# A change to a kernel

A Trainium2 kernel in Tile for eight cores. Each change is traced through the code before it is run; then its result is given, and at the end why.

## The inputs

From the reference program:

~~~python
D_MODEL = 1024
BATCH = 1
SEQ = 512
DEPTH = 1
GRID_W = 64
CTX_LEN = 256
N_HEADS = 8
N_KV_HEADS = 2
HEAD_DIM = 128
ROPE_THETA = 10000.0
Q_BLOCK = 128
CONV_DIM = 512
CONV_WIDTH = 31
FFN_DIM = 2816
FFN_CONV_WIDTH = 3
EPS = 1e-6
Q_DIM = N_HEADS * HEAD_DIM
KV_DIM = N_KV_HEADS * HEAD_DIM
IN_DIM = Q_DIM + 2 * KV_DIM + 2 * CONV_DIM + 2 * D_MODEL
SPLITS = (Q_DIM, Q_DIM + KV_DIM, Q_DIM + 2 * KV_DIM, Q_DIM + 2 * KV_DIM + 2 * CONV_DIM)
kernel_name = 'hybrid_gqa_conformer_convglu_dit_block'
_drawn_inputs = setup_float32
def setup_float32(seed: int = 0) -> dict:
    key = jax.random.key(0)
    ks = jax.random.split(key, 24)
    def nrm(k, shape, scale):
        return jax.random.normal(k, shape, jnp.float32) * scale
    return {
        'x': nrm(ks[0], (BATCH, SEQ, D_MODEL), 1.0),
        'c': nrm(ks[1], (BATCH, D_MODEL), 1.0),
        'ctx': nrm(ks[2], (BATCH, CTX_LEN, D_MODEL), 1.0),
        'c_ctx': nrm(ks[3], (D_MODEL,), 1.0),
        'w_mod': nrm(ks[4], (DEPTH, D_MODEL, 6 * D_MODEL), 0.5 * D_MODEL ** -0.5),
        'b_mod': nrm(ks[5], (DEPTH, 6 * D_MODEL), 0.02),
        'norm1_g': 1.0 + nrm(ks[6], (DEPTH, D_MODEL), 0.02),
        'w_in': nrm(ks[7], (DEPTH, D_MODEL, IN_DIM), D_MODEL ** -0.5),
        'q_norm_g': 1.0 + nrm(ks[8], (DEPTH, HEAD_DIM), 0.02),
        'k_norm_g': 1.0 + nrm(ks[9], (DEPTH, HEAD_DIM), 0.02),
        'w_attn_out': nrm(ks[10], (DEPTH, Q_DIM, D_MODEL), Q_DIM ** -0.5),
        'conv_dw_w': nrm(ks[11], (DEPTH, CONV_WIDTH, CONV_DIM), CONV_WIDTH ** -0.5),
        'conv_dw_b': nrm(ks[12], (DEPTH, CONV_DIM), 0.02),
        'conv_ln_g': 1.0 + nrm(ks[13], (DEPTH, CONV_DIM), 0.02),
        'conv_ln_b': nrm(ks[14], (DEPTH, CONV_DIM), 0.02),
        'w_conv_out': nrm(ks[15], (DEPTH, CONV_DIM, D_MODEL), CONV_DIM ** -0.5),
        'w_out': nrm(ks[16], (DEPTH, D_MODEL, D_MODEL), D_MODEL ** -0.5),
        'norm2_g': 1.0 + nrm(ks[17], (DEPTH, D_MODEL), 0.02),
        'w_up': nrm(ks[18], (DEPTH, D_MODEL, 2 * FFN_DIM), D_MODEL ** -0.5),
        'ffn_dw_w': nrm(ks[19], (DEPTH, FFN_CONV_WIDTH, FFN_DIM), FFN_CONV_WIDTH ** -0.5),
        'ffn_dw_b': nrm(ks[20], (DEPTH, FFN_DIM), 0.02),
        'w_down': nrm(ks[21], (DEPTH, FFN_DIM, D_MODEL), FFN_DIM ** -0.5),
        'final_g': 1.0 + nrm(ks[22], (D_MODEL,), 0.02),
    }
def setup_float32(seed=0):
    import zlib
    import numpy as np
    out = dict(_drawn_inputs(seed))
    spreads = {}
    factors = {'ctx': 8.0,
     'c_ctx': 3.155,
     'b_mod': 2.851,
     'norm1_g': 8.0,
     'q_norm_g': 8.0,
     'k_norm_g': 8.0,
     'conv_dw_b': 22.758,
     'conv_ln_g': 34.018,
     'conv_ln_b': 35.22,
     'norm2_g': 8.0,
     'ffn_dw_b': 23.725,
     'final_g': 8.132}
    for name, (base, spread) in spreads.items():
        noise = np.random.default_rng([zlib.crc32(name.encode()), seed]).standard_normal(out[name].shape)
        drawn = base * np.exp(spread * noise) if base else spread * noise
        out[name] = __import__('jax').numpy.asarray(drawn.astype(out[name].dtype))
    for name, factor in factors.items():
        out[name] = (out[name] * factor).astype(out[name].dtype)
    return out
def setup_inputs():
    return {k: jnp.asarray(v).astype(jnp.bfloat16) for k, v in setup_float32(0).items()}
~~~

## The kernel

This version passes the check below. Parts that the changes do not touch are left out, as marked.

~~~python
from contextlib import ExitStack
import ml_dtypes
import numpy as np
import concourse.bass as bass
from concourse import mybir
F32 = mybir.dt.float32
BF = mybir.dt.bfloat16
H16 = mybir.dt.float16
ACT = mybir.ActivationFunctionType
ALU = mybir.AluOpType
AX = mybir.AxisListType
EPS = 1e-6
GROUPS = [list(range(8))]
ALL = ("core_a", "core_b", "hbm")
def input_shard_spec():
    return {
        "x": (None, ALL, None),
        "ctx": (None, ALL, None),
        "c": (None, ALL),
        "c_ctx": (ALL,),
        "w_mod": (None, ALL, None),
        "conv_dw_w": (None, None, ALL),
# ... lines 23 to 26 left out
    }
def rope_tables():
    inv = 10000.0 ** (-np.arange(0, 64, 2, dtype=np.float64) / 64)
    t = np.arange(512)
    ang = np.concatenate([(t // 64)[:, None] * inv, (t % 64)[:, None] * inv], axis=1)
    ang = np.repeat(ang, 2, axis=1).T
    return np.cos(ang), np.sin(ang)
def kernel(tc, ins, outs):
    nc = tc.nc
    sp, act, dve, pool, pe = nc.sync, nc.scalar, nc.vector, nc.gpsimd, nc.tensor
# ... lines 37 to 49 left out
    c16 = nc.inline_tensor(np.concatenate([perm, eye, cos, sin], 1).astype(np.float16), name="c16")
# ... lines 51 to 53 left out
    pid = sp.partition_id()
    SC = 128.0 ** -0.5
    NC = [128, 128, 96]
    def bc(ap, axis, shape):
        return ap.unsqueeze(axis).broadcast_to(shape)
    with tc.sbuf_pool(name="sb", bufs=1) as sb:
        TAGS = {}
# ... lines 61 to 70 left out
        def T(shape, dt, name):
            if name in TAGS:
                return sb.tile(shape, dt, name=name, tag=TAGS[name][0], bufs=TAGS[name][1])
            return sb.tile(shape, dt, name=name)
        cur = [None, None]
        def P(shape, name, dt=F32, tag=None):
            tag = tag or cur[1][0]
            return cur[0].tile(shape, dt, name=name, tag=tag, bufs=dict(cur[1][1])[tag])
        w_in, w_mod = ins["w_in"][0], ins["w_mod"][0]
        xc = T([96, 1024], BF, "xc")
        cc2 = T([128, 2], BF, "cc2")
        wm = T([128, 6144], BF, "wm")
        prm = T([128, 256], H16, "prm")
        csq = T([128, 2, 512], H16, "csq")
        CBF = T([128, 448], BF, "CBF")
        csk = T([128, 2, 64], H16, "csk")
        wkv = T([128, 2, 8, 256], BF, "wkv")
        wq = T([128, 8, 128], BF, "wq")
        wug = T([128, 8, 384], BF, "wug")
        wao = T([128, 8, 1024], BF, "wao")
        wco = T([128, 4, 1024], BF, "wco")
        wo = T([128, 8, 1024], BF, "wo")
        wua = T([128, 8, 352], BF, "wua")
        wub = T([128, 8, 352], BF, "wub")
        fgb = T([128, 256], BF, "fgb")
        va = T([48, 128], BF, "va")
        va2 = T([18, 128], BF, "va2")
        wrm = T([128, 512], BF, "wrm")
        vb = T([64, 128], BF, "vb")
        vb2 = T([64, 128], BF, "vb2")
        ones = T([128, 128], BF, "ones")
# ... lines 102 to 107 left out
        sp.dma_start(out=xc[0:64, :], in_=ins["x"][0])
        pool.dma_start(out=CBF[:, 0:128], in_=cbf[:, 0:128])
        sp.dma_start(out=wm[:, 0:1024], in_=w_mod[:, 0:1024])
        sp.dma_start(out=wm[:, 1024:2048], in_=w_mod[:, 1024:2048])
        sp.dma_start(out=xc[64:96, :], in_=ins["ctx"][0])
# ... lines 113 to 115 left out
        pool.dma_start(out=va2[16:17, :], in_=ins["k_norm_g"][:, :])
        pool.dma_start(out=va2[17:18, :], in_=ins["q_norm_g"][:, :])
        def wslice(c0, n):
            return w_in[:, bass.ds(pid * n + c0, n)].rearrange("(k p) n -> p k n", p=128)
        w_kv = w_in[:, 1024:1536].rearrange("(k p) (v n) -> p v k n", p=128, v=2)
        for k in range(0, 8, 4):
            sp.dma_start(out=wkv[:, 0, k:k + 4, :], in_=w_kv[:, 0, k:k + 4, :])
        sp.dma_start(out=prm[:], in_=c16[:, 0:256])
        sp.dma_start(out=csk[:], in_=c16[:, 256:1280].rearrange("p (w t) -> p w t", w=2)[:, :, bass.ds(pid * 64, 64)])
        identb, id2h = CBF[:, 0:128], CBF[:, 128:192]
# ... lines 126 to 130 left out
        epsb = T([128, 1], F32, "epsb")
# ... lines 132 to 141 left out
        vr = T([128, 6, 128], BF, "vr")
        hr = T([128, 8, 8, 64], H16, "hr")
        cr = T([128, 4, 8 * 8], BF, "cr")
# ... lines 145 to 148 left out
        hm = h2r[:].bitcast(H16).rearrange("p r k t -> p (r k t)").rearrange("p (k t) -> p k t", k=8)
        ro = h2r[:].rearrange("p r k t -> p (r k t)").rearrange("p (w r f) -> p w r f", w=2, r=8)
        Pe = hr[:].rearrange("p r k t -> p (r k t)")[:, 0:3072].rearrange("p (i s) -> p i s", i=4)
        recvs = [mr, mr2, krx, krc, vr, hr, cr, gr, ar, h2r]
        with ExitStack() as stack, tc.manual_schedule(), tc.collective(replica_groups=GROUPS, shared_outs=[t[:] for t in recvs], sems=18) as cc:
            sems = iter(cc.sems)
            def exch(pairs, acq):
                s = next(sems)
                tot = 0
                for o, i, pat, kind in pairs:
                    kw = {kind: pat}
                    if "p j)" in pat:
                        kw["sizes"] = {"p": 16}
                    elif "(p j)" in pat:
                        kw["sizes"] = {"p": 16}
                    elif "(S q)" in pat:
                        kw["sizes"] = {"q": 16}
                    tot += cc.remote_dma_broadcast_einops(o, i, remote_sem=s, **kw)
                cc.wait_inc(s, tot, acquire=acq)
            def rsqrt(out, in_, tmp, scale, parts=128):
                act.activation(tmp, in_, ACT.Ln, bias=epsb[0:parts], scale=scale)
                act.activation(out, tmp, ACT.Exp, scale=-0.5)
            def pools(tags):
                if cur[0] is not None:
                    stack.close()
                cur[0] = stack.enter_context(tc.psum_pool(name="ps%d" % len(used), bufs=1))
                used.append(1)
                cur[1] = (tags[0][0], tags)
            used = []
            pools([("ps", 7), ("W", 1)])
            W = P([128, 512], "W", F32, "W")
            def warm(n, out=None):
                out = W[:] if out is None else out
                for _ in range(n):
                    pe.matmul(out, lhsT=ones[:], rhs=wrm[:, 0:out.shape[-1]], start=True, stop=True, skip_group_check=True)
            warm(15)
            vap = P([128, 48], "vap", BF)
            pe.transpose(vap[:], va[:], identb[0:48, 0:48])
            V = T([128, 48], F32, "V")
            dve.tensor_copy(V[:], vap[:])
# ... lines 189 to 208 left out
            mp = P([128, 16, 2], "mp")
# ... lines 210 to 212 left out
            dve.scalar_tensor_tensor(ms[:].rearrange("p (n v) -> p n v", v=2), bc(V[:, 0:16], 2, [128, 16, 2]), 0.125, mp[:], ALU.mult, ALU.add)
            exch([(mr[:], ms[:], "R p c -> S p R c", "repeat")], [mr[:]])
            dve.memset(wq[0:1, 0, 0:1], 0.0)
            for k in range(0, 8, 4):
                sp.dma_start(out=wq[:, k:k + 4, :], in_=wslice(0, 128)[:, k:k + 4, :])
            sp.dma_start(out=vb[11:42, 0:64], in_=ins["conv_dw_w"][0])
            sp.dma_start(out=vb[10:41, 64:128], in_=ins["conv_dw_w"][0])
            hp = []
            xn = T([128, 8, 64], H16, "xn")
            for q in range(2):
                t = P([128, 4, 96], "hp%d" % q)
# ... lines 224 to 231 left out
            va2p = P([128, 18], "va2p", BF)
            pe.transpose(va2p[:], va2[:], identb[0:18, 0:18])
            V2 = T([128, 18], F32, "V2")
            dve.tensor_copy(V2[:], va2p[:])
            warm(6)
            dve.memset(wkv[0:1, 1, 0, 0:1], 0.0)
            for k in range(0, 8, 4):
                sp.dma_start(out=wkv[:, 1, k:k + 4, :], in_=w_kv[:, 1, k:k + 4, :])
# ... lines 240 to 249 left out
            lnv = lambda n: ins[n][0].rearrange("(P j) -> j P", j=4)
            pool.dma_start(out=vb2[0:4, :], in_=lnv("conv_ln_g"))
            pool.dma_start(out=vb2[4:8, :], in_=lnv("conv_ln_b"))
            pool.dma_start(out=vb2[43:49, :], in_=ins["ffn_dw_w"][0, :, 0:256].rearrange("t (c p) -> c t p", c=2))
            pool.dma_start(out=vb2[49:52, 0:96], in_=ins["ffn_dw_w"][0, :, 256:352])
            pool.dma_start(out=vb2[52:54, :], in_=ins["ffn_dw_b"][0, 0:256].rearrange("(c p) -> c p", c=2))
            pool.dma_start(out=vb2[54:55, 0:96], in_=ins["ffn_dw_b"][:, 256:352])
# ... lines 257 to 261 left out
            def slab(dst, src, k):
                if k % 2 == 0 and dst is wao:
                    sp.dma_start(out=dst[:, k, :], in_=src[128 * k:128 * k + 128, :])
                else:
                    for e in range(2):
                        sp.dma_start(out=dst[:, k, 512 * e:512 * e + 512], in_=src[128 * k:128 * k + 128, 512 * e:512 * e + 512])
            for k in range(8):
                slab(wao, ins["w_attn_out"][0], k)
            for k in range(8):
                slab(wo, ins["w_out"][0], k)
            w_up = ins["w_up"][0]
            for k in range(0, 8, 2):
                for w, c0 in ((wua, 0), (wub, 2816)):
                    src = w_up[:, bass.ds(pid * 352 + c0, 352)].rearrange("(k p) n -> p k n", p=128)
                    sp.dma_start(out=w[:, k:k + 2, :], in_=src[:, k:k + 2, :])
# ... lines 277 to 287 left out
            for q in range(2):
# ... lines 289 to 296 left out
                for k in range(4):
                    act.activation(hT[:, 4 * q + k, 64:96], hp[q][:, k, 64:96], ACT.Identity,
                                   bias=msum[:, 4 * q + k, 1:2], scale=gs[:, 4 * q + k, 1:2])
            def modh(k, on_act=False):
                o, i = hm[:, k, :].rearrange("p (r t) -> p r t", r=8), hr[:, :, k, :]
                if on_act:
                    act.activation(o, i, ACT.Identity, bias=msum[:, k, 0:1], scale=gs[:, k, 0:1])
                else:
                    dve.tensor_scalar(o, i, gs[:, k, 0:1], msum[:, k, 0:1], ALU.mult, ALU.add)
            xtp = P([128, 8, 64], "xtp", BF)
            for k in range(8):
                pe.transpose(xtp[:, k, :], xc[0:64, 128 * k:128 * k + 128], identb[0:64, 0:64])
            kp = P([128, 2, 96], "kp")
# ... lines 310 to 316 left out
            act.copy(kf[:], kp[:])
# ... lines 318 to 324 left out
            vbp = P([128, 64], "vbp", BF)
            pe.transpose(vbp[:], vb[:], identb[0:64, 0:64])
            VB = T([128, 64], F32, "VB")
            act.copy(VB[:, 0:43], vbp[:, 0:43])
            D = T([128, 34, 64], BF, "D")
            ksp = P([128, 2, 96], "ksp")
            pe.matmul(ksp[:], lhsT=ones[:], rhs=ksq[:], start=True, stop=True)
            rop = P([128, 2, 64], "rop")
            pe.matmul(rop[:], lhsT=permk[:], rhs=kf[:, :, 0:64], start=True, stop=True)
            kl = T([128, 2, 96], F32, "kl")
            krs = T([128, 2, 96], F32, "krs")
            rsqrt(krs[:], ksp[:], kl[:], 1.0 / 128)
            act.copy(xT[:], xtp[:])
            act.activation(kg[:], kf[:, :, 64:96], ACT.Identity, scale=V2[:, 16:17])
            qp = P([128, 512], "qp")
            for k in range(8):
                pe.matmul(qp[:], lhsT=wq[:, k, :], rhs=hm[:, k, :], start=k == 0, stop=k == 7)
# ... lines 342 to 345 left out
            dve.tensor_tensor(kt2[:], rop[:], bc(csk[:, 1, :], 1, [128, 2, 64]), ALU.mult)
# ... lines 347 to 353 left out
            pool.tensor_tensor(D[:], bc(id2h, 1, [128, 34, 64]), bc(VB[:, 9:43], 2, [128, 34, 64]), ALU.mult)
            qsq = T([128, 512], BF, "qsq")
# ... lines 356 to 360 left out
            act.copy(qf[:], qp[:])
            dve.tensor_tensor(qsq[:], qf[:], qf[:], ALU.mult)
            vp = P([96, 256], "vp")
            for k in range(8):
                pe.matmul(vp[:], lhsT=hT[:, k, :], rhs=wkv[:, 1, k, :], start=k == 0, stop=k == 7)
            qro = P([128, 512], "qro")
            pe.matmul(qro[:], lhsT=permq[:], rhs=qf[:], start=True, stop=True)
            qsp = P([128, 512], "qsp")
            pe.matmul(qsp[:], lhsT=ones[:], rhs=qsq[:], start=True, stop=True)
            vd = T([96, 8, 128], BF, "vd")
            for h in range(2):
                act.copy(vd[:, 4 * h:4 * h + 4, :], bc(vp[:, 128 * h:128 * h + 128], 1, [96, 4, 128]))
            lnS = T([128, 1], F32, "lnS")
            dve.memset(lnS[:], float(np.log(SC)))
            act.activation(ql[:], qsp[:], ACT.Ln, bias=epsb[:], scale=1.0 / 128)
            act.activation(ql[:], ql[:], ACT.Exp, bias=lnS[:], scale=-0.5)
            dve.scalar_tensor_tensor(qt1[:], qf[:], V2[:, 17:18], csq[:, 0, :], ALU.mult, ALU.mult)
            dve.tensor_tensor(qt2[:], qro[:], csq[:, 1, :], ALU.mult)
            exch([(vr[:, 0:4, :], vd[0:64], "R (p j) S f -> S (R p) j f", "rearrange"),
                  (vr[:, 4:6, :], vd[64:96], "R (p j) S f -> S (R p) j f", "rearrange")], [vr[:]])
            pools([("S", 1), ("TX", 1), ("G0", 1), ("G1", 1), ("FB", 1)])
            up_ = P([128, 512], "up_", F32, "FB")
            bp_, ap_ = up_[:, 0:256], up_[:, 256:512]
            def ugen():
                for dst, c0 in ((bp_, 64), (ap_, 0)):
                    for k in range(8):
                        for e in range(2):
                            pe.matmul(dst[64 * e:64 * e + 64, :], lhsT=wug[:, k, c0:c0 + 64],
                                      rhs=hm[:, k, e::2], start=k == 0, stop=k == 7, skip_group_check=True)
                        yield
            gp = [P([128, 512], "gp0", F32, "G0"), P([128, 512], "gp1", F32, "G1")]
            def gmm():
                for w in range(2):
                    for k in range(8):
                        pe.matmul(gp[w][:], lhsT=wug[:, k, 128 + 128 * w:256 + 128 * w], rhs=hm[:, k, :], start=k == 0, stop=k == 7)
                        yield
            def step(g, n):
                for _ in range(n):
                    next(g, None)
# ... lines 400 to 407 left out
            SS = P([128, 1536], "SS", F32, "S")
            TX = P([128, 1024], "TX", F32, "TX")
            txv = TX[:, 0:768].rearrange("p (j q) -> p j q", j=6)
            ot = TX[:, 768:896]
            spare = TX[:, 896:1024]
            qi = [slice(128 * i, 128 * i + 128) for i in range(4)]
            xo = [0, 256]
            def S_(i):
                o = 768 * (i % 2)
                b = i % 2
                pe.matmul(SS[:, o + xo[b]:o + xo[b] + 512], lhsT=qT[:, qi[i]], rhs=kxf, start=True, stop=True, skip_group_check=True)
                c0 = o + (512 if b == 0 else 0)
                pe.matmul(SS[:, c0:c0 + 256], lhsT=qT[:, qi[i]], rhs=kcf, start=True, stop=True, skip_group_check=True)
            def M_(i):
                sv = SS[:, 768 * (i % 2):768 * (i % 2) + 768]
                dve.tensor_reduce(nm[:, i:i + 1], sv, AX.X, ALU.max, negate=True)
                act.activation(Pe[:, i, :], sv, ACT.Exp, bias=nm[:, i:i + 1], accum_out=sm[:, i:i + 1])
            def R_(i):
                dve.reciprocal(sm[:, i:i + 1], sm[:, i:i + 1])
                dve.tensor_scalar(dg[:, i, :], id16, sm[:, i:i + 1], None, ALU.mult)
            def X_(i):
                b = i % 2
                for j in range(6):
                    c0 = 512 if b == 0 else 0
                    src = Pe[:, i, xo[b] + j:xo[b] + 512:4] if j < 4 else Pe[:, i, c0 + j - 4:c0 + 256:2]
                    pe.matmul(txv[:, j, :], lhsT=src, rhs=dg[:, i, :], start=True, stop=True, skip_group_check=True)
            def C_(i):
                (dve.tensor_copy if i == 3 else act.copy)(pt[:, :, qi[i]], txv)
            def V_(i):
                for j in range(6):
                    pe.matmul(ot, lhsT=vr[:, j, :], rhs=pt[:, j, qi[i]], start=j == 0, stop=j == 5, skip_group_check=True)
                dve.tensor_copy(ao[:, qi[i]], ot)
# ... lines 440 to 442 left out
            dve.tensor_scalar(us[:], bp_, -40.0, None, ALU.max)
            act.activation(ub[:], us[:], ACT.Exp, scale=-1.0)
            act.activation(us[:], ub[:], ACT.Ln, bias=1.0)
            act.activation(ub[:], us[:], ACT.Exp, scale=-1.0)
            dve.tensor_tensor(qt2[:], qt1[:], qt2[:], ALU.add)
            dve.tensor_tensor(qT[:], qt2[:], ql[:], ALU.mult)
# ... lines 449 to 455 left out
            step(gg_, 3)
            cvp = P([128, 256], "cvp", F32, "FB")
            for d in range(17):
                pe.matmul(cvp[:], lhsT=D[:, 2 * d:2 * d + 2, :], rhs=hpad[:, d:d + 256], start=d == 0, stop=d == 16)
                if d == 8:
# ... lines 461 to 464 left out
            act.activation(cv[:, 1::2], cvp[0:64, :], ACT.Identity, bias=VB[0:64, 8:9])
            act.activation(cv[:, 0::2], cvp[64:128, :], ACT.Identity, bias=VB[64:128, 8:9])
            exch([(cr[:], cv[:].rearrange("c (s t) -> c s t", s=8), "R (p j) S t -> S (R p) j t", "rearrange")], [cr[:]])
# ... lines 468 to 471 left out
            X_(1)
            C_(1)
            S_(3)
            step(gg_, 2)
# ... lines 476 to 478 left out
            dve.tensor_copy(VB2[:], vbp2[:])
            VBh = T([128, 8], F32, "VBh")
            pool.tensor_scalar(VBh[:], VB2[:, 0:8], 0.5, None, ALU.mult)
# ... lines 482 to 484 left out
            mnp = P([128, 64], "mnp", F32, "FB")
# ... lines 486 to 495 left out
            step(gg_, 3)
# ... lines 497 to 504 left out
            X_(3)
# ... lines 506 to 513 left out
            step(gg_, 3)
# ... lines 515 to 522 left out
            step(gg_, 16)
            ge = T([128, 2, 512], H16, "ge")
            act.activation(ge[:, 0, :], gp[0][:], ACT.Tanh, scale=0.5)
            act.activation(ge[:, 1, :], gp[1][:], ACT.Tanh, scale=0.5)
# ... lines 527 to 533 left out
            pools([("ps", 6), ("FA", 1), ("FB", 1)])
            H = [slice(0, 4), slice(4, 8)]
# ... lines 536 to 623 left out
            hh = T([128, 3, 512], BF, "hh")
            def upmm(i, e):
                w, c = up[i]
                n = NC[c]
                for k in range(4 * e, 4 * e + 4):
                    pe.matmul(upt[i][0:n, :], lhsT=w[:, k, 128 * c:128 * c + n], rhs=h2r[:, :, k, :], start=k == 0, stop=k == 7)
            def glu(c, gg):
                n = NC[c]
                tok = lambda ap: ap.rearrange("p (s j q) -> p s j q", s=8, j=4)
                if c < 2:
                    dve.tensor_tensor(hh[0:n, c, :].rearrange("p (j s q) -> p s j q", s=8, j=4), tok(upt[2 * c + 1][0:n, :]), tok(gg[0:n, :]), ALU.mult)
                    return
                for j in range(4):
                    dve.tensor_tensor(hh[0:n, c, 128 * j:128 * j + 128].rearrange("p (s q) -> p s q", s=8),
                                      tok(upt[2 * c + 1][0:n, :])[:, :, j, :], tok(gg[0:n, :])[:, :, j, :], ALU.mult)
            def dconv(c):
                a = upt[2 * c]
                w0, w1, w2 = (VB2[:, 43 + 3 * c + t:44 + 3 * c + t] for t in range(3))
                t = T([128, 512], F32, "ct%d" % c)
                act.activation(t[:], a[:], ACT.Identity, bias=VB2[:, 52 + c:53 + c], scale=w1)
                dve.scalar_tensor_tensor(t[:, 1:512], a[:, 0:511], w0, t[:, 1:512], ALU.mult, ALU.add)
                dve.scalar_tensor_tensor(t[:, 0:511], a[:, 1:512], w2, t[:, 0:511], ALU.mult, ALU.add)
                return t
# ... lines 647 to 669 left out
            def down(j, cs_):
                for e in range(2):
                    if (j, e) not in dn:
                        dn[j, e] = P([128, 512], "dn%d%d" % (j, e))
                    for c in cs_:
                        n = NC[c]
                        pe.matmul(dn[j, e][:], lhsT=hh[0:n, c, 128 * j:128 * j + 128],
                                  rhs=wd[0:n, c, 512 * e:512 * e + 512], start=c == 0, stop=c == 2)
            def send(j):
                yo = T([128, 1024], BF, "yo%d" % j)
                for e in range(2):
                    he = slice(512 * e, 512 * e + 512)
                    dve.tensor_tensor(yo[:, he], dn[j, e][:], g2b[:, he], ALU.mult)
                    if j == 3:
                        exch([(yr[:, j, he], yo[:, he], "R (S q) f -> S (R q) f", "rearrange")], [yr[:, j, he]])
                if j < 3:
                    exch([(yr[:, j, :], yo[:], "R (S q) f -> S (R q) f", "rearrange")], [yr[:, j, :]])
            def reduce_(j):
                w = j // 2
                for h in range(4):
                    pe.matmul(Fp[w][32 * h:32 * h + 32, :], lhsT=selb[:, j, :], rhs=yr[:, j, 256 * h:256 * h + 256],
                              tile_position=(0, 32 * h), start=False, stop=j % 2 == 1, skip_group_check=True)
# ... lines 692 to 695 left out
            def final(w):
                fj, res = T([128, 256], BF, "fj%d" % w), T([128, 256], BF, "res%d" % w)
                act.activation(fj[:], Fp[w][:], ACT.Square, accum_out=fs[:, w:w + 1])
                ftp = P([128, 2], "ftp")
                pe.matmul(ftp[:, 0:1], lhsT=quad32[:], rhs=fs[:, w:w + 1], start=True, stop=True)
                rsqrt(fr[:, w:w + 1], ftp[:, 0:1], fs[:, w:w + 1], 1.0 / 1024)
                dve.scalar_tensor_tensor(res[:], Fp[w][:], fr[:, w:w + 1], fgb[:], ALU.mult, ALU.mult)
                exch([(ro[:, w, :, :], res[:], "R p f -> S p R f", "repeat")], [ro[:, w, :, :]])
            def store(w):
                for h in range(4):
                    (act if h % 2 and w else sp).dma_start(out=ov[w, h], in_=ro[32 * h:32 * h + 32, w, :, :])
# ... lines 707 to 726 left out
~~~

## The check

Each version is built for the chip and then run in the instruction-level simulator with its race detector on. The run must end, and the outputs must be finite and agree with the reference within bounds. A version can fail by a data race, a semaphore race, a deadlock, NaN or inf, wrong values, a read of memory that it has not written, or a refusal by the build. The simulator fills memory that was never written with NaN and refuses most reads of bytes that still belong to an earlier tile. Tile gives a tile its slot at its first write; tiles of one tag take their slots in the order in which the code first writes them, while other ready work may be reordered; a deadlock over slots is found when the kernel is built.

## Change 1, to the kernel above

~~~diff
--- before.py
+++ after.py
@@ -107,20 +107,19 @@
         pool.dma_start(out=cc2[:, 1:2], in_=ins["c_ctx"][:].unsqueeze(1))
         sp.dma_start(out=xc[0:64, :], in_=ins["x"][0])
         pool.dma_start(out=CBF[:, 0:128], in_=cbf[:, 0:128])
-        sp.dma_start(out=wm[:, 0:1024], in_=w_mod[:, 0:1024])
-        sp.dma_start(out=wm[:, 1024:2048], in_=w_mod[:, 1024:2048])
+        sp.dma_start(out=wm[:, 0:2048], in_=w_mod[:, 0:2048])
         sp.dma_start(out=xc[64:96, :], in_=ins["ctx"][0])
         act.dma_start(out=va[0:48, :], in_=ins["b_mod"][0].rearrange("(r p) -> r p", p=128))
         act.dma_start(out=va2[0:8, :], in_=ins["norm1_g"][0].rearrange("(r p) -> r p", p=128))
         act.dma_start(out=va2[8:16, :], in_=ins["norm2_g"][0].rearrange("(r p) -> r p", p=128))
+        act.dma_start(out=prm[:], in_=c16[:, 0:256])
         pool.dma_start(out=va2[16:17, :], in_=ins["k_norm_g"][:, :])
         pool.dma_start(out=va2[17:18, :], in_=ins["q_norm_g"][:, :])
         def wslice(c0, n):
             return w_in[:, bass.ds(pid * n + c0, n)].rearrange("(k p) n -> p k n", p=128)
         w_kv = w_in[:, 1024:1536].rearrange("(k p) (v n) -> p v k n", p=128, v=2)
-        for k in range(0, 8, 4):
-            sp.dma_start(out=wkv[:, 0, k:k + 4, :], in_=w_kv[:, 0, k:k + 4, :])
-        sp.dma_start(out=prm[:], in_=c16[:, 0:256])
+        sp.dma_start(out=wkv[:, 0, :, :], in_=w_kv[:, 0, :, :])
+        sp.dma_start(out=wq[:], in_=wslice(0, 128))
         sp.dma_start(out=csk[:], in_=c16[:, 256:1280].rearrange("p (w t) -> p w t", w=2)[:, :, bass.ds(pid * 64, 64)])
         identb, id2h = CBF[:, 0:128], CBF[:, 128:192]
         selb = CBF[:, 192:320].rearrange("p (j m) -> p j m", j=4)
@@ -168,24 +167,17 @@
             def rsqrt(out, in_, tmp, scale, parts=128):
                 act.activation(tmp, in_, ACT.Ln, bias=epsb[0:parts], scale=scale)
                 act.activation(out, tmp, ACT.Exp, scale=-0.5)
-            def pools(tags):
-                if cur[0] is not None:
-                    stack.close()
-                cur[0] = stack.enter_context(tc.psum_pool(name="ps%d" % len(used), bufs=1))
-                used.append(1)
-                cur[1] = (tags[0][0], tags)
-            used = []
-            pools([("ps", 7), ("W", 1)])
-            W = P([128, 512], "W", F32, "W")
+            cur[0] = stack.enter_context(tc.psum_pool(name="psA", bufs=1))
+            cur[1] = ("s2", [("s2", 2), ("TX", 1), ("OT", 1), ("FB", 1)])
+            PA, PB = P([128, 1024], "PA"), P([128, 1024], "PB")
+            PT = P([128, 1024], "PT", F32, "TX")
+            PO = P([128, 512], "PO", F32, "OT")
+            W = P([128, 512], "W", F32, "FB")
             def warm(n, out=None):
                 out = W[:] if out is None else out
                 for _ in range(n):
                     pe.matmul(out, lhsT=ones[:], rhs=wrm[:, 0:out.shape[-1]], start=True, stop=True, skip_group_check=True)
-            warm(15)
-            vap = P([128, 48], "vap", BF)
-            pe.transpose(vap[:], va[:], identb[0:48, 0:48])
-            V = T([128, 48], F32, "V")
-            dve.tensor_copy(V[:], vap[:])
+            warm(13)
             cs = T([128, 2], H16, "cs")
             ce = T([128, 2], F32, "ce")
             cl = T([128, 2], F32, "cl")
@@ -206,21 +198,20 @@
             dl = T([96, 96], BF, "dl")
             dve.tensor_scalar(dh[:], identb[0:96, 0:96], rs[:], None, ALU.mult)
             dve.scalar_tensor_tensor(dl[:], identb[0:96, 0:96], rs[:], dh[:], ALU.mult, ALU.subtract)
-            mp = P([128, 16, 2], "mp")
+            vap = PT[:, 0:24].bitcast(BF)
+            pe.transpose(vap, va[:], identb[0:48, 0:48])
+            V = T([128, 48], F32, "V")
+            dve.tensor_copy(V[:], vap)
+            mp = PA[:, 0:32].rearrange("p (n v) -> p n v", v=2)
             for n in range(16):
                 pe.matmul(mp[:, n, :], lhsT=wm[:, 128 * n:128 * n + 128], rhs=cs[:], start=True, stop=True)
             ms = T([128, 32], F32, "ms")
-            dve.scalar_tensor_tensor(ms[:].rearrange("p (n v) -> p n v", v=2), bc(V[:, 0:16], 2, [128, 16, 2]), 0.125, mp[:], ALU.mult, ALU.add)
+            dve.scalar_tensor_tensor(ms[:].rearrange("p (n v) -> p n v", v=2), bc(V[:, 0:16], 2, [128, 16, 2]), 0.125, mp, ALU.mult, ALU.add)
             exch([(mr[:], ms[:], "R p c -> S p R c", "repeat")], [mr[:]])
-            dve.memset(wq[0:1, 0, 0:1], 0.0)
-            for k in range(0, 8, 4):
-                sp.dma_start(out=wq[:, k:k + 4, :], in_=wslice(0, 128)[:, k:k + 4, :])
-            sp.dma_start(out=vb[11:42, 0:64], in_=ins["conv_dw_w"][0])
-            sp.dma_start(out=vb[10:41, 64:128], in_=ins["conv_dw_w"][0])
             hp = []
             xn = T([128, 8, 64], H16, "xn")
             for q in range(2):
-                t = P([128, 4, 96], "hp%d" % q)
+                t = (PA[:, 512:896] if q == 0 else PB[:, 0:384]).rearrange("p (k t) -> p k t", k=4)
                 hp.append(t)
                 for k in range(4):
                     xk = xc[:, 512 * q + 128 * k:512 * q + 128 * k + 128]
@@ -229,14 +220,18 @@
                 sl = slice(4 * q, 4 * q + 4)
                 act.copy(xn[:, sl, :], t[:, :, 0:64])
                 exch([(hr[:, :, sl, :], xn[:, sl, :], "R p k t -> S p R k t", "repeat")], [hr[:, :, sl, :]])
-            va2p = P([128, 18], "va2p", BF)
-            pe.transpose(va2p[:], va2[:], identb[0:18, 0:18])
+            va2p = PT[:, 32:41].bitcast(BF)
+            pe.transpose(va2p, va2[:], identb[0:18, 0:18])
             V2 = T([128, 18], F32, "V2")
-            dve.tensor_copy(V2[:], va2p[:])
-            warm(6)
+            dve.tensor_copy(V2[:], va2p)
+            xtp = PT[:, 512:768].bitcast(BF).rearrange("p (k t) -> p k t", k=8)
+            for k in range(8):
+                pe.transpose(xtp[:, k, :], xc[0:64, 128 * k:128 * k + 128], identb[0:64, 0:64])
+            warm(4)
             dve.memset(wkv[0:1, 1, 0, 0:1], 0.0)
-            for k in range(0, 8, 4):
-                sp.dma_start(out=wkv[:, 1, k:k + 4, :], in_=w_kv[:, 1, k:k + 4, :])
+            sp.dma_start(out=vb[11:42, 0:64], in_=ins["conv_dw_w"][0])
+            sp.dma_start(out=vb[10:41, 64:128], in_=ins["conv_dw_w"][0])
+            sp.dma_start(out=wkv[:, 1, :, :], in_=w_kv[:, 1, :, :])
             sp.dma_start(out=vb[8:9, 0:64], in_=ins["conv_dw_b"][:, :])
             sp.dma_start(out=vb[8:9, 64:128], in_=ins["conv_dw_b"][:, :])
             sp.dma_start(out=CBF[:, 128:448], in_=cbf[:, 128:448])
@@ -247,33 +242,11 @@
             for w in range(2):
                 for k in range(0, 8, 2):
                     sp.dma_start(out=wug[:, k:k + 2, 128 + 128 * w:256 + 128 * w], in_=wslice(2560 + 1024 * w, 128)[:, k:k + 2, :])
-            lnv = lambda n: ins[n][0].rearrange("(P j) -> j P", j=4)
-            pool.dma_start(out=vb2[0:4, :], in_=lnv("conv_ln_g"))
-            pool.dma_start(out=vb2[4:8, :], in_=lnv("conv_ln_b"))
-            pool.dma_start(out=vb2[43:49, :], in_=ins["ffn_dw_w"][0, :, 0:256].rearrange("t (c p) -> c t p", c=2))
-            pool.dma_start(out=vb2[49:52, 0:96], in_=ins["ffn_dw_w"][0, :, 256:352])
-            pool.dma_start(out=vb2[52:54, :], in_=ins["ffn_dw_b"][0, 0:256].rearrange("(c p) -> c p", c=2))
-            pool.dma_start(out=vb2[54:55, 0:96], in_=ins["ffn_dw_b"][:, 256:352])
             w_co = ins["w_conv_out"][0].rearrange("(P j) n -> P j n", j=4)
             for c0 in range(2048, 6144, 512):
                 sp.dma_start(out=wm[:, c0:c0 + 512], in_=w_mod[:, c0:c0 + 512])
             for j in range(4):
                 sp.dma_start(out=wco[:, j, :], in_=w_co[:, j, :])
-            def slab(dst, src, k):
-                if k % 2 == 0 and dst is wao:
-                    sp.dma_start(out=dst[:, k, :], in_=src[128 * k:128 * k + 128, :])
-                else:
-                    for e in range(2):
-                        sp.dma_start(out=dst[:, k, 512 * e:512 * e + 512], in_=src[128 * k:128 * k + 128, 512 * e:512 * e + 512])
-            for k in range(8):
-                slab(wao, ins["w_attn_out"][0], k)
-            for k in range(8):
-                slab(wo, ins["w_out"][0], k)
-            w_up = ins["w_up"][0]
-            for k in range(0, 8, 2):
-                for w, c0 in ((wua, 0), (wub, 2816)):
-                    src = w_up[:, bass.ds(pid * 352 + c0, 352)].rearrange("(k p) n -> p k n", p=128)
-                    sp.dma_start(out=w[:, k:k + 2, :], in_=src[:, k:k + 2, :])
             permk = T([128, 128], H16, "permk")
             permq = T([128, 128], H16, "permq")
             pool.tensor_scalar(permk[:], perm16, V2[:, 16:17], None, ALU.mult)
@@ -303,10 +276,7 @@
                     act.activation(o, i, ACT.Identity, bias=msum[:, k, 0:1], scale=gs[:, k, 0:1])
                 else:
                     dve.tensor_scalar(o, i, gs[:, k, 0:1], msum[:, k, 0:1], ALU.mult, ALU.add)
-            xtp = P([128, 8, 64], "xtp", BF)
-            for k in range(8):
-                pe.transpose(xtp[:, k, :], xc[0:64, 128 * k:128 * k + 128], identb[0:64, 0:64])
-            kp = P([128, 2, 96], "kp")
+            kp = PO[:, 0:192].rearrange("p (h t) -> p h t", h=2)
             for k in range(8):
                 for h in range(2):
                     pe.matmul(kp[:, h, :], lhsT=wkv[:, 0, k, 128 * h:128 * h + 128], rhs=hT[:, k, :], start=k == 0 and h == 0, stop=k == 7, skip_group_check=True)
@@ -314,7 +284,7 @@
             kg = T([128, 2, 32], F32, "kg")
             ksq = T([128, 2, 96], BF, "ksq")
             modh(3, True)
-            act.copy(kf[:], kp[:])
+            act.copy(kf[:], kp)
             for k in range(3):
                 modh(k)
             dve.tensor_tensor(ksq[:], kf[:], kf[:], ALU.mult)
@@ -322,28 +292,26 @@
                 modh(k)
             modh(7, True)
             xT = T([128, 8, 64], BF, "xT")
-            vbp = P([128, 64], "vbp", BF)
-            pe.transpose(vbp[:], vb[:], identb[0:64, 0:64])
-            VB = T([128, 64], F32, "VB")
-            act.copy(VB[:, 0:43], vbp[:, 0:43])
-            D = T([128, 34, 64], BF, "D")
-            ksp = P([128, 2, 96], "ksp")
-            pe.matmul(ksp[:], lhsT=ones[:], rhs=ksq[:], start=True, stop=True)
-            rop = P([128, 2, 64], "rop")
-            pe.matmul(rop[:], lhsT=permk[:], rhs=kf[:, :, 0:64], start=True, stop=True)
+            ksp = PA[:, 0:192].rearrange("p (h t) -> p h t", h=2)
+            pe.matmul(ksp, lhsT=ones[:], rhs=ksq[:], start=True, stop=True)
+            rop = PT[:, 128:256].rearrange("p (h t) -> p h t", h=2)
+            pe.matmul(rop, lhsT=permk[:], rhs=kf[:, :, 0:64], start=True, stop=True)
             kl = T([128, 2, 96], F32, "kl")
             krs = T([128, 2, 96], F32, "krs")
-            rsqrt(krs[:], ksp[:], kl[:], 1.0 / 128)
-            act.copy(xT[:], xtp[:])
+            rsqrt(krs[:], ksp, kl[:], 1.0 / 128)
             act.activation(kg[:], kf[:, :, 64:96], ACT.Identity, scale=V2[:, 16:17])
-            qp = P([128, 512], "qp")
+            qp = PB[:, 512:1024]
             for k in range(8):
-                pe.matmul(qp[:], lhsT=wq[:, k, :], rhs=hm[:, k, :], start=k == 0, stop=k == 7)
+                pe.matmul(qp, lhsT=wq[:, k, :], rhs=hm[:, k, :], start=k == 0, stop=k == 7)
+            vbp = PT[:, 64:96].bitcast(BF)
+            pe.transpose(vbp, vb[:], identb[0:64, 0:64])
+            VB = T([128, 64], F32, "VB")
+            D = T([128, 34, 64], BF, "D")
             kd = T([128, 8, 96], H16, "kd")
             kt1 = T([128, 2, 64], F32, "kt1")
             kt2 = T([128, 2, 64], F32, "kt2")
             dve.tensor_tensor(kt1[:], kf[:, :, 0:64], bc(csk[:, 0, :], 1, [128, 2, 64]), ALU.mult)
-            dve.tensor_tensor(kt2[:], rop[:], bc(csk[:, 1, :], 1, [128, 2, 64]), ALU.mult)
+            dve.tensor_tensor(kt2[:], rop, bc(csk[:, 1, :], 1, [128, 2, 64]), ALU.mult)
             dve.tensor_tensor(kt1[:], kt1[:], kt2[:], ALU.add)
             for h in range(2):
                 g = slice(4 * h, 4 * h + 4)
@@ -351,34 +319,36 @@
                 pool.tensor_tensor(kd[:, g, 64:96], bc(kg[:, h, :], 1, [128, 4, 32]), bc(krs[:, h, 64:96], 1, [128, 4, 32]), ALU.mult)
             exch([(krx[:], kd[:, :, 0:64], "R p S t -> S p R t", "rearrange"),
                   (krc[:], kd[:, :, 64:96], "R p S t -> S p R t", "rearrange")], [krx[:], krc[:]])
-            pool.tensor_tensor(D[:], bc(id2h, 1, [128, 34, 64]), bc(VB[:, 9:43], 2, [128, 34, 64]), ALU.mult)
             qsq = T([128, 512], BF, "qsq")
             qf = T([128, 512], H16, "qf")
             qt1 = T([128, 512], F32, "qt1")
             qt2 = T([128, 512], F32, "qt2")
             qT = T([128, 512], H16, "qT")
             ql = T([128, 512], F32, "ql")
-            act.copy(qf[:], qp[:])
+            act.copy(qf[:], qp)
+            act.copy(VB[:, 0:43], vbp[:, 0:43])
+            pool.tensor_tensor(D[:], bc(id2h, 1, [128, 34, 64]), bc(VB[:, 9:43], 2, [128, 34, 64]), ALU.mult)
+            lnv = lambda n: ins[n][0].rearrange("(P j) -> j P", j=4)
+            pool.dma_start(out=vb2[0:4, :], in_=lnv("conv_ln_g"))
+            pool.dma_start(out=vb2[4:8, :], in_=lnv("conv_ln_b"))
+            pool.dma_start(out=vb2[43:49, :], in_=ins["ffn_dw_w"][0, :, 0:256].rearrange("t (c p) -> c t p", c=2))
+            pool.dma_start(out=vb2[49:52, 0:96], in_=ins["ffn_dw_w"][0, :, 256:352])
+            pool.dma_start(out=vb2[52:54, :], in_=ins["ffn_dw_b"][0, 0:256].rearrange("(c p) -> c p", c=2))
+            pool.dma_start(out=vb2[54:55, 0:96], in_=ins["ffn_dw_b"][:, 256:352])
             dve.tensor_tensor(qsq[:], qf[:], qf[:], ALU.mult)
-            vp = P([96, 256], "vp")
-            for k in range(8):
-                pe.matmul(vp[:], lhsT=hT[:, k, :], rhs=wkv[:, 1, k, :], start=k == 0, stop=k == 7)
-            qro = P([128, 512], "qro")
-            pe.matmul(qro[:], lhsT=permq[:], rhs=qf[:], start=True, stop=True)
-            qsp = P([128, 512], "qsp")
-            pe.matmul(qsp[:], lhsT=ones[:], rhs=qsq[:], start=True, stop=True)
-            vd = T([96, 8, 128], BF, "vd")
-            for h in range(2):
-                act.copy(vd[:, 4 * h:4 * h + 4, :], bc(vp[:, 128 * h:128 * h + 128], 1, [96, 4, 128]))
+            qro = PB[:, 0:512]
+            pe.matmul(qro, lhsT=permq[:], rhs=qf[:], start=True, stop=True)
+            qsp = PA[:, 512:1024]
+            pe.matmul(qsp, lhsT=ones[:], rhs=qsq[:], start=True, stop=True)
             lnS = T([128, 1], F32, "lnS")
             dve.memset(lnS[:], float(np.log(SC)))
-            act.activation(ql[:], qsp[:], ACT.Ln, bias=epsb[:], scale=1.0 / 128)
+            act.activation(ql[:], qsp, ACT.Ln, bias=epsb[:], scale=1.0 / 128)
             act.activation(ql[:], ql[:], ACT.Exp, bias=lnS[:], scale=-0.5)
             dve.scalar_tensor_tensor(qt1[:], qf[:], V2[:, 17:18], csq[:, 0, :], ALU.mult, ALU.mult)
-            dve.tensor_tensor(qt2[:], qro[:], csq[:, 1, :], ALU.mult)
-            exch([(vr[:, 0:4, :], vd[0:64], "R (p j) S f -> S (R p) j f", "rearrange"),
-                  (vr[:, 4:6, :], vd[64:96], "R (p j) S f -> S (R p) j f", "rearrange")], [vr[:]])
-            pools([("S", 1), ("TX", 1), ("G0", 1), ("G1", 1), ("FB", 1)])
+            dve.tensor_tensor(qt2[:], qro, csq[:, 1, :], ALU.mult)
+            vp = PO[0:96, 256:512]
+            for k in range(8):
+                pe.matmul(vp, lhsT=hT[:, k, :], rhs=wkv[:, 1, k, :], start=k == 0, stop=k == 7)
             up_ = P([128, 512], "up_", F32, "FB")
             bp_, ap_ = up_[:, 0:256], up_[:, 256:512]
             def ugen():
@@ -388,11 +358,12 @@
                             pe.matmul(dst[64 * e:64 * e + 64, :], lhsT=wug[:, k, c0:c0 + 64],
                                       rhs=hm[:, k, e::2], start=k == 0, stop=k == 7, skip_group_check=True)
                         yield
-            gp = [P([128, 512], "gp0", F32, "G0"), P([128, 512], "gp1", F32, "G1")]
+            gp = []
             def gmm():
                 for w in range(2):
+                    gp.append(P([128, 1024], "gp%d" % w)[:, 0:512])
                     for k in range(8):
-                        pe.matmul(gp[w][:], lhsT=wug[:, k, 128 + 128 * w:256 + 128 * w], rhs=hm[:, k, :], start=k == 0, stop=k == 7)
+                        pe.matmul(gp[w], lhsT=wug[:, k, 128 + 128 * w:256 + 128 * w], rhs=hm[:, k, :], start=k == 0, stop=k == 7)
                         yield
             def step(g, n):
                 for _ in range(n):
@@ -405,47 +376,45 @@
             dg = T([128, 4, 128], H16, "dg")
             pt = T([128, 6, 512], BF, "pt")
             ao = T([128, 512], BF, "ao")
-            SS = P([128, 1536], "SS", F32, "S")
-            TX = P([128, 1024], "TX", F32, "TX")
-            txv = TX[:, 0:768].rearrange("p (j q) -> p j q", j=6)
-            ot = TX[:, 768:896]
-            spare = TX[:, 896:1024]
+            sx, tx, ot = {}, {}, {}
             qi = [slice(128 * i, 128 * i + 128) for i in range(4)]
-            xo = [0, 256]
             def S_(i):
-                o = 768 * (i % 2)
-                b = i % 2
-                pe.matmul(SS[:, o + xo[b]:o + xo[b] + 512], lhsT=qT[:, qi[i]], rhs=kxf, start=True, stop=True, skip_group_check=True)
-                c0 = o + (512 if b == 0 else 0)
-                pe.matmul(SS[:, c0:c0 + 256], lhsT=qT[:, qi[i]], rhs=kcf, start=True, stop=True, skip_group_check=True)
+                sx[i] = P([128, 1024], "sx")
+                pe.matmul(sx[i][:, 0:512], lhsT=qT[:, qi[i]], rhs=kxf, start=True, stop=True)
+                pe.matmul(sx[i][:, 512:768], lhsT=qT[:, qi[i]], rhs=kcf, start=True, stop=True)
             def M_(i):
-                sv = SS[:, 768 * (i % 2):768 * (i % 2) + 768]
-                dve.tensor_reduce(nm[:, i:i + 1], sv, AX.X, ALU.max, negate=True)
-                act.activation(Pe[:, i, :], sv, ACT.Exp, bias=nm[:, i:i + 1], accum_out=sm[:, i:i + 1])
+                dve.tensor_reduce(nm[:, i:i + 1], sx[i][:, 0:768], AX.X, ALU.max, negate=True)
+                act.activation(Pe[:, i, :], sx[i][:, 0:768], ACT.Exp, bias=nm[:, i:i + 1], accum_out=sm[:, i:i + 1])
             def R_(i):
                 dve.reciprocal(sm[:, i:i + 1], sm[:, i:i + 1])
                 dve.tensor_scalar(dg[:, i, :], id16, sm[:, i:i + 1], None, ALU.mult)
             def X_(i):
-                b = i % 2
+                tx[i] = P([128, 8, 128], "tx", F32, "TX")
                 for j in range(6):
-                    c0 = 512 if b == 0 else 0
-                    src = Pe[:, i, xo[b] + j:xo[b] + 512:4] if j < 4 else Pe[:, i, c0 + j - 4:c0 + 256:2]
-                    pe.matmul(txv[:, j, :], lhsT=src, rhs=dg[:, i, :], start=True, stop=True, skip_group_check=True)
+                    src = Pe[:, i, j:512:4] if j < 4 else Pe[:, i, 508 + j:768:2]
+                    pe.matmul(tx[i][:, j, :], lhsT=src, rhs=dg[:, i, :], start=True, stop=True)
             def C_(i):
-                (dve.tensor_copy if i == 3 else act.copy)(pt[:, :, qi[i]], txv)
+                (dve.tensor_copy if i == 3 else act.copy)(pt[:, :, qi[i]], tx[i][:, 0:6, :])
             def V_(i):
+                ot[i] = P([128, 128], "ot", F32, "OT")
                 for j in range(6):
-                    pe.matmul(ot, lhsT=vr[:, j, :], rhs=pt[:, j, qi[i]], start=j == 0, stop=j == 5, skip_group_check=True)
-                dve.tensor_copy(ao[:, qi[i]], ot)
+                    pe.matmul(ot[i][:], lhsT=vr[:, j, :], rhs=pt[:, j, qi[i]], start=j == 0, stop=j == 5)
+                dve.tensor_copy(ao[:, qi[i]], ot[i][:])
             ub = T([128, 256], F32, "ub")
             us = T([128, 256], F32, "us")
             step(ug, 8)
+            dve.tensor_tensor(qt2[:], qt1[:], qt2[:], ALU.add)
             dve.tensor_scalar(us[:], bp_, -40.0, None, ALU.max)
+            dve.tensor_tensor(qT[:], qt2[:], ql[:], ALU.mult)
             act.activation(ub[:], us[:], ACT.Exp, scale=-1.0)
             act.activation(us[:], ub[:], ACT.Ln, bias=1.0)
             act.activation(ub[:], us[:], ACT.Exp, scale=-1.0)
-            dve.tensor_tensor(qt2[:], qt1[:], qt2[:], ALU.add)
-            dve.tensor_tensor(qT[:], qt2[:], ql[:], ALU.mult)
+            vd = T([96, 8, 128], BF, "vd")
+            for h in range(2):
+                act.copy(vd[:, 4 * h:4 * h + 4, :], bc(vp[:, 128 * h:128 * h + 128], 1, [96, 4, 128]))
+            act.copy(xT[:], xtp)
+            exch([(vr[:, 0:4, :], vd[0:64], "R (p j) S f -> S (R p) j f", "rearrange"),
+                  (vr[:, 4:6, :], vd[64:96], "R (p j) S f -> S (R p) j f", "rearrange")], [vr[:]])
             step(ug, 4)
             S_(0)
             step(ug, 4)
@@ -453,35 +422,42 @@
             M_(0)
             dve.tensor_tensor(hpad[:, 8:264], ap_, ub[:], ALU.mult)
             M_(1)
-            step(gg_, 3)
             cvp = P([128, 256], "cvp", F32, "FB")
             for d in range(17):
                 pe.matmul(cvp[:], lhsT=D[:, 2 * d:2 * d + 2, :], rhs=hpad[:, d:d + 256], start=d == 0, stop=d == 16)
-                if d == 8:
+                if d == 7:
                     R_(0)
                     X_(0)
                     C_(0)
             cv = T([64, 512], BF, "cv")
-            act.activation(cv[:, 1::2], cvp[0:64, :], ACT.Identity, bias=VB[0:64, 8:9])
-            act.activation(cv[:, 0::2], cvp[64:128, :], ACT.Identity, bias=VB[64:128, 8:9])
-            exch([(cr[:], cv[:].rearrange("c (s t) -> c s t", s=8), "R (p j) S t -> S (R p) j t", "rearrange")], [cr[:]])
             S_(2)
             R_(1)
             V_(0)
             M_(2)
+            act.activation(cv[:, 1::2], cvp[0:64, :], ACT.Identity, bias=VB[0:64, 8:9])
+            dve.tensor_scalar(cv[:, 0::2], cvp[64:128, :], VB[64:128, 8:9], None, ALU.add)
+            exch([(cr[:], cv[:].rearrange("c (s t) -> c s t", s=8), "R (p j) S t -> S (R p) j t", "rearrange")], [cr[:]])
+            dve.memset(wao[0:1, 0, 0:1], 0.0)
+            def slab(dst, src, k):
+                if k % 2 == 0:
+                    sp.dma_start(out=dst[:, k, :], in_=src[128 * k:128 * k + 128, :])
+                else:
+                    for e in range(2):
+                        sp.dma_start(out=dst[:, k, 512 * e:512 * e + 512], in_=src[128 * k:128 * k + 128, 512 * e:512 * e + 512])
+            for k in range(8):
+                slab(wao, ins["w_attn_out"][0], k)
             X_(1)
             C_(1)
             S_(3)
-            step(gg_, 2)
             vbp2 = P([128, 64], "vbp2", BF, "FB")
             pe.transpose(vbp2[:], vb2[:], identb[0:64, 0:64])
             VB2 = T([128, 64], F32, "VB2")
-            dve.tensor_copy(VB2[:], vbp2[:])
             VBh = T([128, 8], F32, "VBh")
-            pool.tensor_scalar(VBh[:], VB2[:, 0:8], 0.5, None, ALU.mult)
             R_(2)
             V_(1)
             M_(3)
+            dve.tensor_copy(VB2[:], vbp2[:])
+            pool.tensor_scalar(VBh[:], VB2[:, 0:8], 0.5, None, ALU.mult)
             mnp = P([128, 64], "mnp", F32, "FB")
             for j in range(4):
                 pe.matmul(mnp[:], lhsT=o512[:], rhs=cr[:, j, :], start=j == 0, stop=j == 3)
@@ -493,7 +469,6 @@
             pool.tensor_tensor(xsq[:], xcn[:], xcn[:], ALU.mult)
             X_(2)
             C_(2)
-            step(gg_, 3)
             mp2 = P([128, 32], "mp2", F32, "FB")
             for n in range(32):
                 pe.matmul(mp2[:, n:n + 1], lhsT=wm[:, 2048 + 128 * n:2176 + 128 * n], rhs=cs[:, 0:1], start=True, stop=True)
@@ -502,6 +477,7 @@
             dve.scalar_tensor_tensor(ms2[:], V[:, 16:48], 0.125, mp2[:], ALU.mult, ALU.add)
             exch([(mr2[:], ms2[:], "R p c -> S p R c", "repeat")], [mr2[:]])
             V_(2)
+            step(gg_, 3)
             X_(3)
             C_(3)
             vrp = P([128, 64], "vrp", F32, "FB")
@@ -511,7 +487,7 @@
             vrs = T([128, 64], F32, "vrs")
             rsqrt(vrs[:], vrp[:], vl[:], 1.0)
             act.preload_act_table_set("exp_and_others")
-            step(gg_, 3)
+            step(gg_, 4)
             z = T([128, 4, 64], F32, "z")
             tz = T([128, 4, 64], F32, "tz")
             sl_ = T([128, 4, 64], BF, "sl_")
@@ -520,10 +496,18 @@
             pool.tensor_tensor(z[:], z[:], bc(VBh[:, 4:8], 2, [128, 4, 64]), ALU.add)
             V_(3)
             exch([(ar[:], ao[:].rearrange("p (s t) -> p s t", s=8), "R p S t -> S p R t", "rearrange")], [ar[:]])
+            dve.memset(wo[0:1, 0, 0:1], 0.0)
+            for k in range(8):
+                slab(wo, ins["w_out"][0], k)
+            w_up = ins["w_up"][0]
+            for k in range(0, 8, 2):
+                for w, c0 in ((wua, 0), (wub, 2816)):
+                    src = w_up[:, bass.ds(pid * 352 + c0, 352)].rearrange("(k p) n -> p k n", p=128)
+                    sp.dma_start(out=w[:, k:k + 2, :], in_=src[:, k:k + 2, :])
             step(gg_, 16)
             ge = T([128, 2, 512], H16, "ge")
-            act.activation(ge[:, 0, :], gp[0][:], ACT.Tanh, scale=0.5)
-            act.activation(ge[:, 1, :], gp[1][:], ACT.Tanh, scale=0.5)
+            act.activation(ge[:, 0, :], gp[0], ACT.Tanh, scale=0.5)
+            act.activation(ge[:, 1, :], gp[1], ACT.Tanh, scale=0.5)
             exch([(gr[:, :, w, :], ge[:, w, :].rearrange("p (s t) -> p s t", s=8), "R p S t -> S p R t", "rearrange")
                   for w in range(2)], [gr[:]])
             act.activation(tz[:], z[:], ACT.Tanh)
@@ -531,7 +515,9 @@
             dve.scalar_tensor_tensor(sl_[:], tz[:], 1.0, z[:], ALU.add, ALU.mult)
             D3 = T([128, 3, 128], BF, "D3")
             pool.tensor_tensor(D3[:], bc(identb, 1, [128, 3, 128]), bc(VB2[:, 49:52], 2, [128, 3, 128]), ALU.mult)
-            pools([("ps", 6), ("FA", 1), ("FB", 1)])
+            stack.close()
+            cur[0] = stack.enter_context(tc.psum_pool(name="psB", bufs=1))
+            cur[1] = ("ps", [("ps", 6), ("FA", 1), ("FB", 1)])
             H = [slice(0, 4), slice(4, 8)]
             mt = T([128, 8, 64], F32, "mt")
             mm = T([128, 8, 64], BF, "mm")
~~~

### Trace

**Step 1, the hunks in order.**
- Loads: `wm[:, 0:2048]` in one DMA; `prm` moves to the ACT queue; `wkv` half 0 and `wq` become single DMAs, `wq` earlier.
- PSUM: `pools` goes; pool `psA` has tags s2 (2), TX, OT, FB; fixed tiles PA, PB, PT, PO, W.
- `vap` moves after `dl`; `vap`, `va2p`, `xtp`, `vbp`, `rop` become views of PT; `mp`, `ksp`, `qsp` and the first `hp` of PA; the second `hp`, `qp`, `qro` of PB; `kp`, `vp` of PO.
- `vb`, `vb2`, `wao`, `wo`, `wua`, `wub` loads move later; memsets added on `wao`, `wo`, and removed on `wq`.
- `xT`, `VB`, `D`, `vd` and the `vr` exchange move later; `vp` matmuls move.
- Attention: per-block `sx`, `tx`, `ot`; `gp` allocated inside `gmm`; `step(gg_, n)` counts move; half of `cv` goes to VectorE.
- `psB` is opened by hand.

**Step 2, PSUM space.** `[128, 1024]` F32 is 4096 bytes, two banks. s2 takes 2 x 2 = 4 banks, TX 2, OT 1, FB 1: 8 of 8, 16384 bytes exactly. Every tile of FB and OT is at most 2048 bytes. It fits.

**Step 3, do the views stay inside banks?** PA: `mp` 0:32 and `ksp` 0:192 in its first bank, `hp[0]` 512:896 and `qsp` 512:1024 in its second. PB: `hp[1]` 0:384 and `qro` 0:512 first, `qp` 512:1024 second. PT: `vap` 0:24, `va2p` 32:41, `vbp` 64:96, `rop` 128:256, all first; `xtp` 512:768 second. PO: `kp` 0:192, `vp` 256:512. Bitcast widths are 48, 18, 64 and 512 BF elements, matching the shapes. All starts are on whole words and counts are even, so the transposes meet the Trainium skill's PSUM page, where a 2-byte transpose writes pairs of slots as words.

**Step 4, can a start flag destroy a neighbour?** That page says a first matmul clears bits over bank and quadrants, not data. `rop` is one finished matmul when `vbp` is transposed into its bank, so its values remain for `kt2`. `vp` starts in the bank of `kp` after all eight `kp` trips. In `kp`, k=0,h=0 clears; h=1 then overwrites on clear bits; k=1 to 7 add. `qsp` starts after `hp[0]` is complete. No open group loses its bits.

**Step 5, can one bank be hit by two engines?** PT holds `vbp`, written by TensorE and read by ScalarE, beside `rop`, read by VectorE. Both are views of one tile, so Tile's same-bank tracking within a tensor orders them. The same covers `bp_` read while `ap_` is written. `cvp` is read by ScalarE on partitions 0:64 and VectorE on 64:128: different quadrants, and one tile as well.

**Step 6, s2 slots in write order.** PA (`mp`), PB (`hp[1]`), `sx[0]`, `sx[1]`, `sx[2]`, `sx[3]`, `gp0`, `gp1`. `S_(0)` needs PA's last read, `act.activation(ql[:], qsp, ACT.Ln...)`, which is above it. `S_(1)` needs PB's, `dve.tensor_tensor(qt2[:], qro...)`, above. `S_(2)` needs `M_(0)` and `S_(3)` needs `M_(1)`; both are earlier. Would an early `step(gg_)` put `gp0` ahead of `sx[2]`? The three earlier steps are removed; the first is after `V_(2)`, past `M_(3)`. `gp0` then waits on `M_(2)`, `gp1` on `M_(3)`. No slot waits on a later instruction.

**Step 7, TX, OT, FB.** `tx[0]` needs PT's last reads: `act.copy(VB...)`, `kt2`, and `act.copy(xT[:], xtp)`, the latest, still above `S_(0)`. `tx[1]` waits for `C_(0)`, which ScalarE has before `C_(1)`; likewise through `tx[3]`. `ot[0]` waits for the `vd` copies of `vp`; they precede `V_(0)`. FB: W, `up_`, `cvp`, `vbp2`, `mnp`, `mp2`, `vrp`. W is only written by TensorE. `up_` ends at the `hpad` product, above `cvp`. `cvp` ends at the two `cv` writes, above `vbp2`. `vbp2` ends at `dve.tensor_copy(VB2[:], vbp2[:])`, moved behind `M_(3)` but above `mnp`; `M_(3)` needs only `S_(3)`, already ahead of `vbp2` on TensorE. No cycle appears.

**Step 8, attention indices.** `sx` holds 512 x-keys then 256 context keys for every block. j=0 reads 0:512:4, j=3 reads 3:512:4, j=4 reads 512:768:2, j=5 reads 513:768:2, each 128 elements. The old even block had this layout, and the odd block's swapped offsets are removed on both sides. `tx` j=0..3 fill the first bank, 4 and 5 the second; `C_` reads only 0:6. `M_` reads 0:768, all written.

**Step 9, generators.** `ug` takes 8+4+4 = 16 trips, eight for `bp_` and eight for `ap_`; `us` reads `bp_` after trip 8, `hpad` reads `ap_` after trip 16. `gg_` takes 3+4+16 = 23 against 16 needed, so `gp[1]` exists before `ge`. `hm` lies on `h2r`: could a remote write arrive before the late `gp` matmuls read it? As before, `ge` and the `gr` send follow those matmuls; the send into `h2r` is not printed, and its position is not altered.

**Step 10, moved reads and loads.** `V` is now written before `ms`, its first printed use. `VB` is copied before `D` and before `cv`; column 8 is inside 0:43. `vb` loads stand before the `vbp` transpose, `vb2` loads before `vbp2`. `qT` is complete before `S_(0)`. `vr` is sent and waited for before `V_(0)`. Exchange order stays mr, hr, hr, kr, vr, cr, mr2, ar, gr, so semaphores pair as before on every core.

**Step 11, queues.** The memset on `wao` follows the VectorE `cv` write, and SP stalls there until `cvp` ends. What `cvp` needs from SP (`wug`, `CBF[:, 128:448]` and `vb` among it) was issued above. `wo` waits behind `V_(3)`, whose inputs do not include later SP loads. Both matrices are consumed under `psB`. The pool-queue `vb2` loads wait behind `D`, which needs `VB` and nothing later. Removing the `wq` memset removes a delay only; the printed first reader of `wq` is `qp`.

**Step 12, new operand.** `dve.tensor_scalar(cv[:, 0::2], cvp[64:128, :], VB[64:128, 8:9], None, ALU.add)` has one PSUM tensor, a per-partition scalar on the same partitions, and a BF output in SBUF at partition 0, the same shift as the ScalarE form. The two engines write alternate 2-byte elements, no byte twice.

**Step 13, unseen.** The lines that fill TAGS are not printed, so shared SBUF slots for `wq`, `D`, `xT` or `vd` cannot be checked; input_shard_spec is partly left out. `spare` and `pools` have no remaining printed use.

**Step 14, weighing.** No printed line yields a fault. The riskiest new access is the shared PT tile, held until `act.copy(xT[:], xtp)`, which stands above `X_(0)` and so frees TX in time. The remaining risk is SBUF tag order in unseen lines. The forecast is a pass.

Verdict before the run: it passes the check (chance of passing: 77 in 100).

### Result

The version passed the check.

## Why change 1 passed

A near version read memory that it had not written, or went out of bounds:

~~~text
concourse.bass_interp.WorkerFailure: Worker process crashed during simulation: 1 (exit code 1), 2 (exit code 1), 3 (exit code 1), 4 (exit code 1), 5 (exit code 1), 6 (exit code 1), 8 (exit code 1)
Worker 1 raised RuntimeError: Attempt to read data for sbuf tensor VB_367 (id: 68) accessed memory that's uninitialized
(The other workers' errors are in this exception's `raised`, and on stderr.)
~~~

From that version to this one:

~~~diff
--- before.py
+++ after.py
@@ -320,4 +320,12 @@
             exch([(krx[:], kd[:, :, 0:64], "R p S t -> S p R t", "rearrange"),
                   (krc[:], kd[:, :, 64:96], "R p S t -> S p R t", "rearrange")], [krx[:], krc[:]])
+            qsq = T([128, 512], BF, "qsq")
+            qf = T([128, 512], H16, "qf")
+            qt1 = T([128, 512], F32, "qt1")
+            qt2 = T([128, 512], F32, "qt2")
+            qT = T([128, 512], H16, "qT")
+            ql = T([128, 512], F32, "ql")
+            act.copy(qf[:], qp)
+            act.copy(VB[:, 0:43], vbp[:, 0:43])
             pool.tensor_tensor(D[:], bc(id2h, 1, [128, 34, 64]), bc(VB[:, 9:43], 2, [128, 34, 64]), ALU.mult)
             lnv = lambda n: ins[n][0].rearrange("(P j) -> j P", j=4)
@@ -328,12 +336,4 @@
             pool.dma_start(out=vb2[52:54, :], in_=ins["ffn_dw_b"][0, 0:256].rearrange("(c p) -> c p", c=2))
             pool.dma_start(out=vb2[54:55, 0:96], in_=ins["ffn_dw_b"][:, 256:352])
-            qsq = T([128, 512], BF, "qsq")
-            qf = T([128, 512], H16, "qf")
-            qt1 = T([128, 512], F32, "qt1")
-            qt2 = T([128, 512], F32, "qt2")
-            qT = T([128, 512], H16, "qT")
-            ql = T([128, 512], F32, "ql")
-            act.copy(qf[:], qp)
-            act.copy(VB[:, 0:43], vbp[:, 0:43])
             dve.tensor_tensor(qsq[:], qf[:], qf[:], ALU.mult)
             qro = PB[:, 0:512]
~~~

The easiest place to break is the moved `D` product. `VB` is now filled by `act.copy(VB[:, 0:43], vbp[:, 0:43])`, and that line stands directly above `pool.tensor_tensor(D[:], ... bc(VB[:, 9:43], ...), ALU.mult)`. Columns 9 to 42 lie inside 0:43, so Tile sees a write before the read and makes the Pool instruction wait for ScalarE.

The near version has the same lines in another order. There the `D` product follows the key exchange at once, and `act.copy(VB[:, 0:43], ...)` comes only after the `vb2` loads. In straight code like this, Tile by itself makes a read depend only on writes already traced, so nothing made `D` wait. The message names `VB_367` as uninitialized. It names no reader, but the differing lines hold only one, the `D` product, and move the copy from below it to above it; the printed `cv` reads of `VB` follow the copy in both versions.

The rule comes from the code order and the message, together with Tile's tracking of earlier accesses. In the kernel before the change, `act.copy(VB...)` stood just after the `vbp` transpose, well above `D`.

The PSUM slot risks close in printed code. The PSUM pool is 4 + 2 + 1 + 1 = 8 banks, and the s2 order PA, PB, four `sx`, `gp0`, `gp1` puts each reuse after the previous tile's last read.

On a chip. No chip run of this version is shown, and a pass in the simulator leaves that open.

The trace in hindsight. Step 10 decided the real risk: "`VB` is copied before `D` and before `cv`; column 8 is inside 0:43". The near run shows that this order is what matters. Recounted, the 8 banks, the 16 `ug` trips, the 3 + 4 + 16 = 23 `gg_` steps against 16 and the s2 rotation all hold.

Step 13 left the TAGS lines open, and step 9 rested on an unprinted send into `h2r`. That the kernel was built settles the first; the pass settles the second for the simulator only. Step 14 ranked the PT tile as riskiest; that slot does free in time, but the `VB` order was the break the near version hit.

To carry over. When a PSUM-to-SBUF copy is moved down past its transpose, check that each reader of the copied tile, here the Pool product on `VB`, still stands below the copy in the code. In straight code Tile by itself orders a read only after writes already traced.
